# Placement of the ones-column initialisation of the two `vx` value buffers within VectorE's forget-gate prologue

A Trainium2 kernel in raw Bass, reviewed for correctness before it was run.

## The reference

~~~python
import jax
import jax.numpy as jnp
from jax import lax
import numpy as np
D_MODEL = 1024
BATCH = 1
SEQ = 1024
DEPTH = 1
DEC_BATCH = 8
DEC_SEQ = 1
PAST_LEN = 1024
PAGE_SIZE = 128
N_META = 16
BLOCK = 128
FOX_HEADS = 8
FOX_DH = 64
FOX_W = FOX_HEADS * FOX_DH
GLA_HEADS = 4
GLA_DK = 64
GLA_DV = 128
GLA_K = GLA_HEADS * GLA_DK
GLA_V = GLA_HEADS * GLA_DV
GLA_RANK = 16
GLA_TAU = 16.0
D_FF = ((-(-8 * D_MODEL // 3) + 255) // 256) * 256
LN_EPS = 1e-5
NORM_EPS = 1e-6
NEG_INF = -1e30
ALPHA = (2.0 * DEPTH) ** 0.25
BETA = (8.0 * DEPTH) ** -0.25
IN_SPLITS = (FOX_W, FOX_W, FOX_W, FOX_HEADS, GLA_K, GLA_K, GLA_V, GLA_V, GLA_RANK, D_MODEL, D_MODEL)
N_IN = sum(IN_SPLITS)
kernel_name = 'fox_gla_hybrid_step'
def _layer_norm(x, g, b):
    xf = x.astype(jnp.float32)
    mu = jnp.mean(xf, axis=-1, keepdims=True)
    var = jnp.mean(jnp.square(xf - mu), axis=-1, keepdims=True)
    y = (xf - mu) * lax.rsqrt(var + LN_EPS) * g.astype(jnp.float32) + b.astype(jnp.float32)
    return y.astype(x.dtype)
def _project_in(x, w_in, b_f, w_a2, b_a):
    lead = x.shape[:-1]
    idx = np.cumsum(IN_SPLITS)[:-1].tolist()
    qa, ka, va, fa, qb, kb, vb, rb, alr, ga, gb = jnp.split(x @ w_in, idx, axis=-1)
    heads = lambda t, h: t.reshape(*lead, h, t.shape[-1] // h)
    lf = jax.nn.log_sigmoid((fa + b_f).astype(jnp.float32))
    lg = jax.nn.log_sigmoid((alr @ w_a2 + b_a).astype(jnp.float32)) / GLA_TAU
    return (heads(qa, FOX_HEADS), heads(ka, FOX_HEADS), heads(va, FOX_HEADS), lf,
            heads(qb, GLA_HEADS) * (GLA_DK ** -0.5), heads(kb, GLA_HEADS), heads(vb, GLA_HEADS),
            heads(lg, GLA_HEADS), rb, ga, gb)
def _fox_prompt(q, k, v, lf):
    b, l, h, dh = q.shape
    pad = (-l) % BLOCK
    lp = l + pad
    nb = lp // BLOCK
    pw = ((0, 0), (pad, 0), (0, 0), (0, 0))
    q, k, v = jnp.pad(q, pw), jnp.pad(k, pw), jnp.pad(v, pw)
    c = jnp.cumsum(jnp.pad(lf, pw[:3]), axis=1)
    c_keys = c.transpose(0, 2, 1)
    pos = jnp.arange(lp)
    q_blocks = q.reshape(b, nb, BLOCK, h, dh).transpose(1, 0, 2, 3, 4)
    c_blocks = c.reshape(b, nb, BLOCK, h).transpose(1, 0, 3, 2)
    p_blocks = pos.reshape(nb, BLOCK)
    scale = dh ** -0.5
    def block(args):
        qi, ci, pi = args
        s = jnp.einsum('bqhd,bkhd->bhqk', qi, k).astype(jnp.float32) * scale
        s = s + ci[..., None] - c_keys[:, :, None, :]
        mask = (pos[None, :] <= pi[:, None]) & (pos[None, :] >= pad)
        s = jnp.where(mask, s, NEG_INF)
        p = jax.nn.softmax(s, axis=-1).astype(v.dtype)
        return jnp.einsum('bhqk,bkhd->bqhd', p, v)
    o = lax.map(block, (q_blocks, c_blocks, p_blocks))
    return o.transpose(1, 0, 2, 3, 4).reshape(b, lp, h, dh)[:, pad:]
def _fox_sample(q, k, v, lf, ck, cv, clf, page_table):
    b, t, h, dh = q.shape
    k_all = jnp.concatenate([ck[page_table].reshape(b, -1, h, dh), k.astype(ck.dtype)], axis=1)
    v_all = jnp.concatenate([cv[page_table].reshape(b, -1, h, dh), v.astype(cv.dtype)], axis=1)
    lf_all = jnp.concatenate([clf[page_table].reshape(b, -1, h).astype(jnp.float32), lf], axis=1)
    past = k_all.shape[1] - t
    c = jnp.cumsum(lf_all, axis=1).transpose(0, 2, 1)
    s = jnp.einsum('bqhd,bkhd->bhqk', q, k_all.astype(q.dtype)).astype(jnp.float32) * dh ** -0.5
    s = s + c[:, :, past:, None] - c[:, :, None, :]
    kpos = jnp.arange(past + t)
    qpos = past + jnp.arange(t)
    s = jnp.where(kpos[None, :] <= qpos[:, None], s, NEG_INF)
    p = jax.nn.softmax(s, axis=-1).astype(v_all.dtype)
    return jnp.einsum('bhqk,bkhd->bqhd', p, v_all)
def _gla_prompt(q, k, v, lg):
    b, l, h, dk = q.shape
    dv = v.shape[-1]
    pad = (-l) % BLOCK
    lp = l + pad
    nc = lp // BLOCK
    pw = ((0, 0), (pad, 0), (0, 0), (0, 0))
    def chunks(t):
        t = jnp.pad(t.astype(jnp.float32), pw)
        return t.reshape(b, nc, BLOCK, h, t.shape[-1]).transpose(1, 0, 3, 2, 4)
    causal = jnp.tril(jnp.ones((BLOCK, BLOCK), dtype=bool))
    def step(state, inp):
        qc, kc, vc, gc = inp
        bc = jnp.cumsum(gc, axis=2)
        diff = bc[:, :, :, None, :] - bc[:, :, None, :, :]
        decay = jnp.exp(jnp.where(causal[:, :, None], diff, -jnp.inf))
        scores = jnp.einsum('bhtsd,bhsd->bhts', qc[:, :, :, None, :] * decay, kc)
        o = (jnp.einsum('bhts,bhsv->bhtv', scores, vc)
             + jnp.einsum('bhtd,bhdv->bhtv', qc * jnp.exp(bc), state))
        b_last = bc[:, :, -1:, :]
        k_dec = kc * jnp.exp(b_last - bc)
        state = (jnp.exp(b_last[:, :, 0, :])[..., None] * state
                 + jnp.einsum('bhsd,bhsv->bhdv', k_dec, vc))
        return state, o
    s0 = jnp.zeros((b, h, dk, dv), jnp.float32)
    s_fin, o = lax.scan(step, s0, (chunks(q), chunks(k), chunks(v), chunks(lg)))
    o = o.transpose(1, 0, 3, 2, 4).reshape(b, lp, h, dv)[:, pad:]
    return o, s_fin
def _gla_sample(q, k, v, lg, state):
    def step(s, inp):
        qt, kt, vt, gt = inp
        s = jnp.exp(gt)[..., None] * s + kt[..., :, None] * vt[..., None, :]
        return s, jnp.einsum('bhd,bhdv->bhv', qt, s)
    tmaj = lambda t: t.astype(jnp.float32).transpose(1, 0, 2, 3)
    s_new, o = lax.scan(step, state.astype(jnp.float32), (tmaj(q), tmaj(k), tmaj(v), tmaj(lg)))
    return o.transpose(1, 0, 2, 3), s_new
def _merge(x, o_a, o_b, rb, ga, gb, gla_norm_g, w_pa, w_pb, w_o, g, b):
    lead = x.shape[:-1]
    ob = o_b.astype(jnp.float32)
    ob = ob * lax.rsqrt(jnp.mean(jnp.square(ob), axis=-1, keepdims=True) + NORM_EPS) * gla_norm_g.astype(jnp.float32)
    ob = (ob.reshape(*lead, GLA_V) * jax.nn.silu(rb.astype(jnp.float32))).astype(x.dtype)
    y_a = o_a.reshape(*lead, FOX_W).astype(x.dtype) @ w_pa
    y_b = ob @ w_pb
    mixed = jax.nn.sigmoid(ga) * y_a + jax.nn.sigmoid(gb) * y_b
    return _layer_norm(ALPHA * x + mixed @ w_o, g, b)
def _ffn(x, w_gate, w_up, w_down, g, b):
    hdn = jax.nn.silu(x @ w_gate) * (x @ w_up)
    return _layer_norm(ALPHA * x + hdn @ w_down, g, b)
def setup_inputs(seed: int = 0) -> dict:
    key = jax.random.key(seed)
    ks = jax.random.split(key, 24)
    n_pages = PAST_LEN // PAGE_SIZE
    n_used = DEC_BATCH * n_pages
    n_pool = n_used + max(1, n_used // 4)
    nrm = lambda k, shape, s: jax.random.normal(k, shape, jnp.float32) * s
    page_table = jax.random.permutation(ks[5], n_pool)[:n_used].reshape(DEC_BATCH, n_pages).astype(jnp.int32)
    return {
        'x_prompt': nrm(ks[0], (BATCH, SEQ, D_MODEL), 1.0),
        'x_sample': nrm(ks[1], (DEC_BATCH, DEC_SEQ, D_MODEL), 1.0),
        'cache_k': nrm(ks[2], (DEPTH, n_pool, PAGE_SIZE, FOX_HEADS, FOX_DH), 1.0),
        'cache_v': nrm(ks[3], (DEPTH, n_pool, PAGE_SIZE, FOX_HEADS, FOX_DH), 1.0),
        'cache_lf': jax.nn.log_sigmoid(nrm(ks[4], (DEPTH, n_pool, PAGE_SIZE, FOX_HEADS), 1.0)),
        'state_gla': nrm(ks[6], (DEPTH, DEC_BATCH, GLA_HEADS, GLA_DK, GLA_DV), 1.0),
        'page_table': page_table,
        'meta': nrm(ks[7], (N_META, D_MODEL), 1.0),
        'w_in': nrm(ks[8], (DEPTH, D_MODEL, N_IN), D_MODEL ** -0.5),
        'b_f': nrm(ks[9], (DEPTH, FOX_HEADS), 0.1),
        'w_a2': nrm(ks[10], (DEPTH, GLA_RANK, GLA_K), GLA_RANK ** -0.5),
        'b_a': nrm(ks[11], (DEPTH, GLA_K), 0.1),
        'gla_norm_g': 1.0 + nrm(ks[12], (DEPTH, GLA_DV), 0.1),
        'w_pa': nrm(ks[13], (DEPTH, FOX_W, D_MODEL), FOX_W ** -0.5),
        'w_pb': nrm(ks[14], (DEPTH, GLA_V, D_MODEL), GLA_V ** -0.5),
        'w_o': nrm(ks[15], (DEPTH, D_MODEL, D_MODEL), D_MODEL ** -0.5 * BETA),
        'ln1_g': 1.0 + nrm(ks[16], (DEPTH, D_MODEL), 0.1),
        'ln1_b': nrm(ks[17], (DEPTH, D_MODEL), 0.05),
        'w_gate': nrm(ks[18], (DEPTH, D_MODEL, D_FF), D_MODEL ** -0.5),
        'w_up': nrm(ks[19], (DEPTH, D_MODEL, D_FF), D_MODEL ** -0.5),
        'w_down': nrm(ks[20], (DEPTH, D_FF, D_MODEL), D_FF ** -0.5 * BETA),
        'ln2_g': 1.0 + nrm(ks[21], (DEPTH, D_MODEL), 0.1),
        'ln2_b': nrm(ks[22], (DEPTH, D_MODEL), 0.05),
    }
def reference(x_prompt, x_sample, cache_k, cache_v, cache_lf, state_gla, page_table,
              meta, w_in, b_f, w_a2, b_a, gla_norm_g, w_pa, w_pb, w_o, ln1_g, ln1_b,
              w_gate, w_up, w_down, ln2_g, ln2_b):
    bsz = x_prompt.shape[0]
    meta_b = jnp.broadcast_to(meta[None].astype(x_prompt.dtype), (bsz, N_META, D_MODEL))
    hp = jnp.concatenate([meta_b, x_prompt], axis=1)
    hs = x_sample
    kp_rows, vp_rows, lfp_rows, gp_states = [], [], [], []
    ks_rows, vs_rows, lfs_rows, gs_states = [], [], [], []
    for l in range(DEPTH):
        qa, ka, va, lf, qb, kb, vb, lg, rb, ga, gb = _project_in(hp, w_in[l], b_f[l], w_a2[l], b_a[l])
        o_a = _fox_prompt(qa, ka, va, lf)
        o_b, s_fin = _gla_prompt(qb, kb, vb, lg)
        hp = _merge(hp, o_a, o_b, rb, ga, gb, gla_norm_g[l], w_pa[l], w_pb[l], w_o[l], ln1_g[l], ln1_b[l])
        hp = _ffn(hp, w_gate[l], w_up[l], w_down[l], ln2_g[l], ln2_b[l])
        kp_rows.append(ka)
        vp_rows.append(va)
        lfp_rows.append(lf)
        gp_states.append(s_fin)
        qa, ka, va, lf, qb, kb, vb, lg, rb, ga, gb = _project_in(hs, w_in[l], b_f[l], w_a2[l], b_a[l])
        o_a = _fox_sample(qa, ka, va, lf, cache_k[l], cache_v[l], cache_lf[l], page_table)
        o_b, s_new = _gla_sample(qb, kb, vb, lg, state_gla[l])
        hs = _merge(hs, o_a, o_b, rb, ga, gb, gla_norm_g[l], w_pa[l], w_pb[l], w_o[l], ln1_g[l], ln1_b[l])
        hs = _ffn(hs, w_gate[l], w_up[l], w_down[l], ln2_g[l], ln2_b[l])
        ks_rows.append(ka)
        vs_rows.append(va)
        lfs_rows.append(lf)
        gs_states.append(s_new)
    y_prompt = hp[:, N_META:]
    y_sample = hs
    return (y_prompt, y_sample,
            jnp.stack(kp_rows), jnp.stack(vp_rows), jnp.stack(lfp_rows), jnp.stack(gp_states),
            jnp.stack(ks_rows), jnp.stack(vs_rows), jnp.stack(lfs_rows), jnp.stack(gs_states))
_drawn_inputs = setup_inputs
def setup_inputs(seed=0):
    import zlib
    import numpy as np
    out = dict(_drawn_inputs(seed))
    spreads = {}
    factors = {'gla_norm_g': 3.72}
    for name, (base, spread) in spreads.items():
        noise = np.random.default_rng([zlib.crc32(name.encode()), seed]).standard_normal(out[name].shape)
        drawn = base * np.exp(spread * noise) if base else spread * noise
        out[name] = jnp.asarray(drawn.astype(out[name].dtype))
    for name, factor in factors.items():
        out[name] = (out[name] * factor).astype(out[name].dtype)
    return out
~~~

## The kernel before

This version failed with a data race:

~~~text
RaceCondition: Single-core race (core 0)
WRITE(vx0_98) without proper synchronization with prior op READ(fz_70) which is Activation instruction #25, but this WRITE is only synchronized with Activation instructions through #24.
Prior Instruction I-8408 : ACT Activation wait:S[fz_ready]>=3 out=[dt.float32@fe_71_set:[[1048, 8], [1, 1048]]] in=[dt.float32@fz_70_set:[[1048, 8], [1, 1048]], 0, 1, 0] func=ActivationFunctionType.Abs  update:S[fe]++1
Current Instruction I-10589 : DVE Memset wait:S[bank_free7]>=2 out=[dt.float32@vx0_98_set+64:[[1728, 128], [192, 9], [1, 64]]] mode=Const constant=1065353216  update:S[dve_steps]++1
~~~

Parts that the change does not touch are left out, as marked.

~~~python
from contextlib import ExitStack
import numpy as np
import concourse.bass as bass
from concourse import mybir
F32 = mybir.dt.float32
F32R = mybir.dt.float32r
BF16 = mybir.dt.bfloat16
I32 = mybir.dt.int32
ALU = mybir.AluOpType
ACT = mybir.ActivationFunctionType
AX = mybir.AxisListType.X
P = 128
D = 1024
KT = D // P
META, SEQ, NB = 16, 1024, 8
TP = META + SEQ
T = TP + NB
NT = 9
TAIL = TP - 8 * P
CHUNKS = [(0, 352), (352, 352), (704, 344)]
FH, DH = 8, 64
FW = FH * DH
GH, GDK, GDV = 4, 64, 128
GK, GV = GH * GDK, GH * GDV
RANK = 16
TAU = 16.0
DFF = 2816
PAGE, NPAGE = 128, 8
NPOOL = 80
ALPHA = 2.0 ** 0.25
NEG = -1e30
O_FA = 3 * FW
O_QB = O_FA + FH
O_KB = O_QB + GK
O_VB = O_KB + GK
O_RB = O_VB + GV
O_AL = O_RB + GV
O_GA = O_AL + RANK
O_GB = O_GA + D
RING = 3
PAN_QKV = 1
PAN_GLA = PAN_QKV + 12
PAN_MERGE = PAN_GLA + 12
PAN_O = PAN_MERGE + 24
PAN_FFN = PAN_O + 8
FGROUPS = DFF // (2 * P)
PANELS = PAN_FFN + 6 * FGROUPS
ROW_ALR = 32
def width(t):
    return P if t < 8 else TAIL
SEG = 384
SEGS = -(-TP // SEG)
NI = 2 * NT
PER_SEG = SEG // P
GROUPS = 2 * SEGS
# ... lines 56 to 65 left out
TILES = probability_tiles()
NTILE = len(TILES)
TILES_TO = [sum(x[0] <= k for x in TILES) for k in range(GROUPS)]
FIRST = [min(x for x in range(NTILE) if TILES[x][0] == k) for k in range(GROUPS)] + [NTILE]
ITEM_AT = {0: 6, 2: 7, 4: 8, 6: 9, 8: 10, 10: 11, 11: 12, 13: 13, 16: 14, 18: 15, 19: 16, 23: 17}
NEXT_ITEM_AT = {25: 0, 27: 1, 29: 2, 31: 3, 33: 4, 35: 5}
ROWS_AT = {1: 1, 7: 2, 15: 3, 18: 4, 25: 5}
NEXT_ROWS_AT = 32
ST_BANKS, MIX_BANK, LAG, RING_P = [3, 4], 5, 2, 4
STEPS = NTILE
UNITS = [("q", 0), ("q", 1), ("q", 2), ("k", 0), ("k", 1), ("k", 2), ("v", 0), ("kt", 0), ("v", 1), ("kt", 1),
         ("v", 2), ("kt", 2), ("vt", 0), ("vt", 1), ("vt", 2)]
GATE_UNITS = [(m, c) for m in range(3) for c in range(3)]
SLICE = 7
# ... lines 80 to 85 left out
UNIT_DONE = units_done([24 if k in "qkv" else {0: 4, 1: 4, 2: 3 if k == "kt" else 2}[g] for k, g in UNITS])
GATE_DONE = units_done([24] * len(GATE_UNITS))
# ... lines 88 to 105 left out
XT_BANKS = [(2 * t + g) % 8 for t in range(NT) for g in range(2)]
G_LG, G_KTURN, G_VTURN = [6, 7, 6], [6, 7, 6], [[7, 6, 7], [6, 7, 6]]
G_VB, G_OS = [6, 7, 6, 7], 6
FFN_PER = [5, 5, 5, 5, 5, 5, 3, 3]
MEAN_BANKS, SQ_BANKS = [6, 7, 6], [7, 6, 7]
A3, B3 = [0, 1, 2], [3, 4, 5]
OUT_BANKS = [6, 7, 0, 1, 2, 3, 4, 5]
GATE_BANKS = [[4, 5, 6], [7, 4, 5], [6, 7, 4], [5, 6, 7]]
GLA_COLUMNS = [O_RB + P * m for m in range(GH)] \
    + [c for i in range(2) for c in (O_QB + P * i, O_KB + P * i, O_VB + 2 * P * i, O_VB + 2 * P * i + P)]
SILU = ACT.Silu
KV_STORES = 6
def build(nc, IN, OUT):
    es = ExitStack()
    with es:
        sems = {}
        def sem(name):
            if name not in sems:
                sems[name] = es.enter_context(nc.semaphore(name))
# ... lines 125 to 128 left out
        psum = es.enter_context(nc.psum_tensor("psum", [P, 8, 512], F32))
# ... lines 130 to 159 left out
        OHB = top[0]
        oh = keep("oh", [P, 8, T], F32R)
        OLB = top[0]
# ... lines 163 to 165 left out
        HALF = 4 * T * 4
        WA = size([RANK, GK], F32)
        wa2 = nc.alloc_sbuf_tensor_at("wa2", [RANK, GK], F32, offset=R1 + R1N - WA)
        GATED = R1 + R1N - WA - HALF
# ... lines 170 to 183 left out
        LFP = R1 + size([P, T], F32) + 2 * size([NB, FW], F32)
        C_AFTER = LFP + size([P, NB, NPAGE, FH], F32) + size([P, 4, NB], F32) + size([NB, FH], F32)
# ... lines 186 to 194 left out
        a, b = at_a(), at_b()
        vx = [a(f"vx{e}", [P, NT, 3 * DH]) for e in range(2)]
        low = a("low", [P, P])
        identb = a("identb", [P, P], BF16)
# ... lines 199 to 202 left out
        SMALL = 32 * 80
        LFS = GATED - SMALL - 2048
# ... lines 205 to 239 left out
        negc_dram = nc.dram_tensor("negc_scratch", [FH, TP], F32, kind="Internal").ap()
        alr_dram = nc.dram_tensor("alr_scratch", [RANK, T], F32, kind="Internal").ap()
# ... lines 242 to 265 left out
        def _(sp):
# ... lines 267 to 316 left out
            sp.dma_start(alr_dram, alr_early[:, :]).then_inc(sem("alr_stored"), 16)
            sp.wait_ge(sem("negc_ready"), 1)
            sp.dma_start(negc_dram, negc[:, :]).then_inc(sem("negc_stored"), 16)
            sp.wait_ge(sem("negc_stored"), 16)
# ... lines 321 to 332 left out
            def store_pair(j):
# ... lines 334 to 341 left out
                o = OUT["v_prompt"][0, 0].rearrange("t h d -> t (h d)")
                v = vx[j % 2]
                for h in range(2):
                    cols = slice(P * j + DH * h, P * j + DH * h + DH)
                    sp.dma_start(o[0:8 * P, cols].rearrange("(t p) c -> p t c", p=P),
                                 v[:, 0:8, 2 * DH * h:2 * DH * h + DH]).then_inc(sem("kv_stored"), 16)
                    sp.dma_start(o[8 * P:TP, cols],
                                 v[0:TAIL, 8, 2 * DH * h:2 * DH * h + DH]).then_inc(sem("kv_stored"), 16)
            for j in range(4):
                for m in range(3):
# ... lines 352 to 461 left out
        def _(pe):
            B = Banks()
# ... lines 464 to 522 left out
            take(4)
            pe.wait_ge(sem("negc_ready"), 1)
            for t in range(NT):
                w = width(t)
# ... lines 527 to 594 left out
            def scores(p, n, rows_before):
                h, i = divmod(n, NT)
                qh, _, kh, _ = qk[p % 2]
                nq, nk = width(i), min(P * (i + 1), TP)
                rows = slice(DH * h, DH * h + DH)
                if n == 0:
                    n6, n7 = unit_uses(p, 6)
# ... lines 602 to 625 left out
            def tile_scores(g):
                j, x = divmod(g, NTILE)
                k, l, h, t, c0, n, _ = TILES[x]
                qh, ql, kh, kl = qk[j % 2]
                rows, w, b = slice(DH * h, DH * h + DH), width(t), ST_BANKS[g % 2]
                if g >= 2:
                    pe.wait_ge(sem("probs_ready"), g - 1)
# ... lines 633 to 646 left out
            def mix(g):
# ... lines 648 to 656 left out
                pe.wait_ge(sem("probs_ready"), g + 1)
                last = mm(psum[:, MIX_BANK, off:off + n], vx[j % 2][0:w, t, DH * h:DH * h + P],
                          pt[0:w, g % RING_P, 0:n], start=(t == 0), stop=end)
                last.then_inc(sem("mixed_in"), 1)
# ... lines 661 to 901 left out
        def _(act):
            B = Banks()
# ... lines 904 to 947 left out
            def unit(p, u):
# ... lines 949 to 952 left out
                if kind in "qk":
                    filled(b)
                    do((qh if kind == "q" else kh)[:, c0:c0 + cw], psum[:, b, 0:cw], ACT.Copy,
                       scale=DH ** -0.5 if kind == "q" else 1.0).then_inc(sem("qk_high"), 1)
                    B.use(b)
                elif kind == "v":
# ... lines 959 to 965 left out
                else:
                    v = vx[p % 2]
                    if g == 0 and p >= 2:
                        act.wait_ge(sem("kv_stored"), KV_STORES * 16 * (p - 1))
                    filled(b)
                    if g < 2:
                        read(b, do(v[:, 4 * g:4 * g + 4, :].rearrange("p t (b c) -> p t b c", c=DH)[:, :, 0:3:2, :],
                                   bank(b).rearrange("p (t h c) -> p t h c", t=4, h=2), ACT.Copy))
                    else:
                        do(skv[32:32 + NB, P * p:P * p + P], psum[0:NB, b, P:2 * P], ACT.Copy)\
                            .then_inc(sem("sv_ready"), 1)
                        act.wait_ge(sem("sv_ready"), p + 1)
                        read(b, do(v[0:TAIL, 8, :].rearrange("p (b c) -> p b c", c=DH)[:, 0:3:2, :],
                                   psum[0:TAIL, b, 0:P].rearrange("p (h c) -> p h c", h=2), ACT.Copy))
            def gate_unit(i):
# ... lines 981 to 1076 left out
                do(gx[:, 0:TP], gx[:, 0:TP], ACT.Exp, scale=1.0 / TAU).then_inc(sem("decays"), 1)
                act.wait_ge(sem("gl_ready"), i + 1)
                do(gl[:, :, :], gl[:, :, :], ACT.Exp, scale=1.0 / TAU).then_inc(sem("decays"), 1)
                skip(A3 + B3)
                for c, (c0, cw) in enumerate(CHUNKS):
                    filled(A3[c])
                    read(A3[c], do(gvT[:, c0:c0 + cw], psum[:, A3[c], 0:cw], ACT.Copy))
                for g, b in enumerate(G_KTURN):
                    filled(b)
                    if g < 2:
                        ins = do(ke_tok[:, 4 * g:4 * g + 4, :], bank(b).rearrange("p (t c) -> p t c", t=4),
                                 ACT.Copy)
                    else:
                        ins = do(ke_tok[0:TAIL, 8, :], psum[0:TAIL, b, 0:P], ACT.Copy)
                    read(b, ins)
                def values_turned(v):
                    for g, b in enumerate(G_VTURN[v]):
                        filled(b)
                        cols = slice(v * P, (v + 1) * P)
                        if g < 2:
                            ins = do(vb_tok[:, 4 * g:4 * g + 4, cols],
                                     bank(b).rearrange("p (t c) -> p t c", t=4), ACT.Copy)
                        else:
                            do(vs_tok[:, cols], psum[0:NB, b, P:2 * P], ACT.Copy).then_inc(sem("vs_ready"), 1)
                            ins = do(vb_tok[0:TAIL, 8, cols], psum[0:TAIL, b, 0:P], ACT.Copy)
                        read(b, ins)
                v1 = [(b, B.after(b)) for b in B3]
                skip(B3)
                values_turned(0)
                for c, (c0, cw) in enumerate(CHUNKS):
                    b, full = v1[c]
                    act.wait_ge(bank_full[b], full)
                    do(gvT[:, c0:c0 + cw], psum[:, b, 0:cw], ACT.Copy).then_inc(bank_free[b], 1)
                values_turned(1)
                for c in range(NT + 1):
                    if c < NT:
                        skip([2 * (c % 2), 6 + c % 2])
                    if c > 0:
                        q, n = c - 1, width(c - 1)
                        b = 4 + q % 2
                        filled(b)
                        src = psum[:, b, 0:2 * P].rearrange("p (h c) -> p h c", h=2)[:, :, 0:n]
                        do(go[:, :, q * P:q * P + n], src, ACT.Copy).then_inc(sem("go_ready"), 1)
                        read(b, do(gsq[:, :, q * P:q * P + n], src, ACT.Square))
                skip(G_VB)
                filled(G_OS)
                src = psum[:, G_OS:G_OS + 2, 0:NB]
                do(go[:, :, TP:T], src, ACT.Copy).then_inc(sem("go_ready"), 1)
                read(G_OS, do(gsq[:, :, TP:T], src, ACT.Square))
                act.wait_ge(sem("state_ready"), NT * i + NT)
                for hh_ in range(2):
                    rows = slice(64 * hh_, 64 * hh_ + 64)
                    act.dma_start(OUT["gla_prompt"][0, 0, bass.ds(2 * i + hh_, 1), :, :]
                                  .rearrange("h d v -> (h d) v"), stt[rows, :]).then_inc(sem("stt_stored"), 16)
                act.wait_ge(sem("sst_ready"), NB * i + NB)
                for hh_ in range(2):
                    rows = slice(64 * hh_, 64 * hh_ + 64)
                    act.dma_start(OUT["gla_sample"][0][:, bass.ds(2 * i + hh_, 1), :, :]
                                  .rearrange("b h d v -> d (b h) v"), sst[rows, :, :])\
                        .then_inc(sem("sst_stored"), 16)
                for h in range(2):
                    for c, (c0, cw) in enumerate(CHUNKS):
                        b = (A3, B3)[h][c]
                        filled(b)
                        read(b, do(gsq[:, h, c0:c0 + cw], psum[:, b, 0:cw], ACT.Ln, scale=1.0 / GDV,
                                   bias=eps[:, 0:1]))
                for h in range(2):
                    for b in (A3, B3)[h]:
                        settled(b)
                    do(gsq[:, h, :], gsq[:, h, :], ACT.Exp, scale=-0.5).then_inc(sem("root_ready"), 1)
            act.wait_ge(sem("stt_stored"), 64)
            act.wait_ge(sem("sst_stored"), 64)
            act.wait_ge(sem("gated_ready"), 4)
            for h in range(GH):
                do(oh[:, 4 + h, :], gated[:, h, :], ACT.Copy).then_inc(sem("og_high"), 1)
            with act.Fori(0, KT) as m:
                B.loop(m, [2, 2, 2, 2, 2, 2, 0, 0])
                for c, (c0, cw) in enumerate(CHUNKS):
                    filled(A3[c])
                    if c == 0:
                        act.wait_ge(sem("o_split"), 4)
                    read(A3[c], do(mixed[:, bass.ds(m, 1), c0:c0 + cw], psum[:, A3[c]:A3[c] + 1, 0:cw],
                                   ACT.Sigmoid))
                for c, (c0, cw) in enumerate(CHUNKS):
                    filled(B3[c])
                    read(B3[c], do(sgb[:, c0:c0 + cw], psum[:, B3[c], 0:cw], ACT.Sigmoid))
                skip(A3 + B3)
                act.wait_ge(sem("mixed_ready"), 3 * m + 3)
                B.end(KT)
            for c, (c0, cw) in enumerate(CHUNKS):
                for q in range(2):
                    do(oh[:, 4 * q:4 * q + 4, c0:c0 + cw], mixed[:, 4 * q:4 * q + 4, c0:c0 + cw], ACT.Copy)\
                        .then_inc(sem("mixed_high"), 1)
            for m in range(KT):
                skip((A3, B3)[m % 2])
            def norm(tag, eps_col, gain, shift, high):
                skip(MEAN_BANKS)
                def squares(c):
                    c0, cw = CHUNKS[c]
                    act.wait_ge(sem(f"{tag}_dev"), 2 * c + 1)
                    for q in range(2):
                        if q == 1:
                            act.wait_ge(sem(f"{tag}_dev"), 2 * c + 2)
                        do(ysq[:, c % 2, 4 * q:4 * q + 4, 0:cw], mixed[:, 4 * q:4 * q + 4, c0:c0 + cw],
                           ACT.Square).then_inc(sem(f"{tag}_sq"), 1)
                def root(c):
                    c0, cw = CHUNKS[c]
                    b = SQ_BANKS[c]
                    filled(b)
                    ins = do(yrst[:, c0:c0 + cw], psum[:, b, 0:cw], ACT.Sqrt, scale=1.0 / D,
                             bias=eps[:, eps_col:eps_col + 1])
                    read(b, ins)
                def affine(c):
                    c0, cw = CHUNKS[c]
                    for k in range(KT):
                        if k % 4 == 0:
                            act.wait_ge(sem(f"{tag}_norm"), 2 * c + k // 4 + 1)
                        do(mixed[:, k, c0:c0 + cw], mixed[:, k, c0:c0 + cw], ACT.Identity,
                           scale=lnp[:, gain, k:k + 1], bias=lnp[:, shift, k:k + 1]).then_inc(sem(f"{tag}_aff"), 1)
                    if high:
                        for q in range(2):
                            act.wait_ge(sem(f"{tag}_aff"), KT * c + 4 * q + 4)
                            do(xh[:, 4 * q:4 * q + 4, c0:c0 + cw], mixed[:, 4 * q:4 * q + 4, c0:c0 + cw],
                               ACT.Copy).then_inc(sem("x1_high"), 1)
                squares(0)
                squares(1)
                root(0)
                squares(2)
                affine(0)
                root(1)
                affine(1)
                root(2)
                affine(2)
            norm("ln1", 1, 0, 1, True)
            act.wait_ge(sem("x1_split"), 6)
            for k in range(KT):
                do(mixed[:, k, :], mixed[:, k, :], ACT.Copy, scale=ALPHA).then_inc(sem("y_scaled"), 1)
            with act.Fori(0, FGROUPS) as g:
                B.loop(g, FFN_PER)
                for u in range(2):
                    for c, (c0, cw) in enumerate(CHUNKS):
                        filled(A3[c])
                        read(A3[c], do(sg[:, u, c0:c0 + cw], psum[:, A3[c], 0:cw], SILU))
                    skip(B3)
                    for c, (c0, cw) in enumerate(CHUNKS):
                        n = 3 * u + c
                        act.wait_ge(sem("hidden"), 6 * g + n + 1)
                        do(hh[:, u, c0:c0 + cw], hf[:, n % 2, 0:cw], ACT.Copy).then_inc(sem("hidden_high"), 1)
                for c in range(3):
                    skip(OUT_BANKS)
                B.end(FGROUPS)
            norm("ln2", 1, 2, 3, False)
            y_p, y_s = OUT["y_prompt"][0], OUT["y_sample"][:, 0, :]
            for t in range(NT):
                w = P if t < 8 else NB
                b0, b1 = (2 * t) % 6, (2 * t + 1) % 6
                filled(b0)
                if t >= 2:
                    act.wait_ge(sem(f"y_stored{t % 2}"), 16 * (t // 2))
                read(b0, do(yout[0:w, t % 2, 0:512], psum[0:w, b0, :], ACT.Copy))
                B.use(b1)
                settled(b0)
                settled(b1)
                dst = y_p[t * P:(t + 1) * P, :] if t < 8 else y_s
                act.dma_start(dst, yout[0:w, t % 2, :]).then_inc(sem(f"y_stored{t % 2}"), 16)
            act.wait_ge(sem("y_stored0"), 16 * 5)
            act.wait_ge(sem("y_stored1"), 16 * 4)
            act.wait_ge(sem("lf_stored"), 48)
            act.wait_ge(sem("skv_stored"), 32)
        @block.vector
        def _(dve):
            B = Banks()
            ve = nc.vector
            def filled(b):
                dve.wait_ge(bank_full[b], B.after(b))
            def read(b, ins):
                ins.then_inc(bank_free[b], 1)
                B.use(b)
            def settled(b):
                dve.wait_ge(bank_free[b], B.before(b))
            def skip(banks):
                for b in banks:
                    B.use(b)
            chain = [0]
            def link(ins):
                chain[0] += 1
                ins.then_inc(sem("dve_steps"), 1)
                dve.wait_ge(sem("dve_steps"), chain[0])
            for n in range(2 * NT):
                t, g, b = n // 2, n % 2, XT_BANKS[n]
                rows = P if t < 8 else TAIL + NB
                dve.wait_ge(sem("xh_ready"), n + 1)
                src = bank(b).rearrange("p (k c) -> p k c", k=4)[:, :, 0:rows]
                cols = slice(t * P, t * P + rows)
                read(b, ve.tensor_tensor(xl[:, 4 * g:4 * g + 4, cols], src, f(xh[:, 4 * g:4 * g + 4, cols]),
                                         ALU.subtract))
            skip(A3)
            link(ve.memset(lones[:, :], 1.0))
            for b in range(8):
                settled(b)
            for e in range(2):
                link(ve.memset(vx[e][:, :, DH:2 * DH], 1.0))
            link(ve.memset(nmax[:, :], 0.0))
            dve.wait_ge(sem("fz_ready"), 3)
            link(ve.tensor_scalar(lfT[:, :], fz[:, :], 0.0, None, ALU.min))
            dve.wait_ge(sem("fe"), 3)
            ve.tensor_tensor(lfT[:, :], lfT[:, :], fe[:, :], ALU.subtract).then_inc(sem("lf_ready"), 1)
            dve.wait_ge(sem("lf_ready"), 1)
            ve.tensor_tensor_scan(negc[:, :], lones[:, :], lfT[:, 0:TP], 0.0, ALU.mult, ALU.subtract)\
                .then_inc(sem("negc_ready"), 1)
            filled(3)
            ve.tensor_copy(slf[:, :], psum[0:NB, 3, NT * FH:(NT + 1) * FH]).then_inc(sem("slf_ready"), 1)
            link(ve.tensor_copy(lf_tok[0:TAIL, 8, :], psum[0:TAIL, 3, 8 * FH:9 * FH]))
            read(3, ve.tensor_copy(lf_tok[:, 0:8, :], psum[:, 3, 0:8 * FH].rearrange("p (t h) -> p t h", h=FH)))
            filled(4)
            link(ve.memset(negc_tok[:, 8, :], 0.0))
            link(ve.tensor_copy(negc_tok[0:TAIL, 8, :], psum[0:TAIL, 4, 8 * FH:9 * FH]))
            read(4, ve.tensor_copy(negc_tok[:, 0:8, :], psum[:, 4, 0:8 * FH].rearrange("p (t h) -> p t h", h=FH)))
            settled(4)
            dve.sem_inc(sem("negc_turned"), 1)
            def unit(p, u):
                kind, g = UNITS[u]
                b = unit_bank(len(UNITS) * p + u)
                c0, cw = CHUNKS[g]
                qh, ql, kh, kl = qk[p % 2]
                if kind in "qk":
                    high, lower = (qh, ql) if kind == "q" else (kh, kl)
                    filled(b)
                    dve.wait_ge(sem("qk_high"), 6 * p + u + 1)
                    read(b, ve.scalar_tensor_tensor(
                        out=lower[:, c0:c0 + cw], in0=psum[:, b, 0:cw], scalar=DH ** -0.5 if kind == "q" else 1.0,
                        in1=f(high[:, c0:c0 + cw]), op0=ALU.mult, op1=ALU.subtract))
                elif kind == "kt":
                    if g == 0:
                        if p > 0:
                            dve.wait_ge(sem("kv_stored"), KV_STORES * 16 * p)
                        else:
                            dve.wait_ge(sem("alr_stored"), 16)
                    filled(b)
                    if g < 2:
                        ins = ve.tensor_copy(k_tok[:, 4 * g:4 * g + 4, :],
                                             bank(b).rearrange("p (t c) -> p t c", t=4))
                    else:
                        ve.tensor_copy(skv[0:NB, P * p:P * p + P], psum[0:NB, b, P:2 * P])\
                            .then_inc(sem("stok"), 1)
                        ve.tensor_copy(sq_tok[:, P * p:P * p + P], psum[0:NB, b, 2 * P:3 * P])\
                            .then_inc(sem("stok"), 1)
                        dve.wait_ge(sem("stok"), 2 * p + 2)
                        ins = ve.tensor_copy(k_tok[0:TAIL, 8, :], psum[0:TAIL, b, 0:P])
                    read(b, ins)
                else:
                    B.use(b)
            def maxima(p, n):
                h, i = divmod(n, NT)
                nq, nk = width(i), min(P * (i + 1), TP)
                if n % NT == 0:
                    dve.wait_ge(sem(f"cb_loaded{h}"), 16 * p + 16)
                dve.wait_ge(sem("scores_full"), NI * p + n + 1)
                if p > 0 and n % PER_SEG == 0:
                    dve.wait_ge(sem("rows_full"), GROUPS * (p - 1) + n // PER_SEG + 1)
                s = psum[0:nq, 0:3, :].rearrange("p b c -> p (b c)")[:, 0:nk]
                ve.tensor_tensor_reduce(out=s, in0=s, in1=cb[0:nq, h, 0:nk], scale=-1.0, scalar=3e38,
                                        op0=ALU.add, op1=ALU.min, accum_out=nmax[0:nq, n:n + 1])\
                    .then_inc(sem("scores_read"), 1)
            def max_split(p, k):
                dve.wait_ge(sem("scores_read"), NI * p + PER_SEG * (k + 1))
                cols = slice(PER_SEG * k, PER_SEG * (k + 1))
                ve.tensor_copy(nms[:, cols, 0], nmax[:, cols]).then_inc(sem("max_high"), 1)
                dve.wait_ge(sem("max_high"), GROUPS * p + k + 1)
                ve.tensor_tensor(nms[:, cols, 1], nmax[:, cols], f(nms[:, cols, 0]), ALU.subtract)\
                    .then_inc(sem("max_split"), 1)
            def item(p, n):
                maxima(p, n)
                if n % PER_SEG == PER_SEG - 1:
                    max_split(p, n // PER_SEG)
            def outputs(j, k):
                h, s = divmod(k, SEGS)
                rows, sums, n = slice(DH * h, DH * h + DH), slice(DH - DH * h, 2 * DH - DH * h), \
                    min(SEG, TP - SEG * s)
                dve.wait_ge(sem("o_copied"), GROUPS * j + k + 1)
                ve.reciprocal(rec[rows, 0:n], of[sums, k % 2, 0:n]).then_inc(sem("recip"), 1)
                dve.wait_ge(sem("recip"), GROUPS * j + k + 1)
                ve.tensor_tensor(o32[rows, j, SEG * s:SEG * s + n], of[rows, k % 2, 0:n], rec[rows, 0:n],
                                 ALU.mult).then_inc(sem("o_read"), 1)
            for g in range(-STEPS, 4 * STEPS + LAG + 1):
                j, x = divmod(g, STEPS)
                if 0 <= g < 4 * STEPS and x in ITEM_AT:
                    item(j, ITEM_AT[x])
                if j < 3 and x in NEXT_ITEM_AT:
                    item(j + 1, NEXT_ITEM_AT[x])
                if g >= LAG + 1:
                    j2, x2 = divmod(g - LAG - 1, STEPS)
                    if x2 + 1 in FIRST:
                        outputs(j2, TILES[x2][0])
                if j < 3:
                    for u in range(len(UNITS)):
                        if UNIT_DONE[u] == x:
                            unit(j + 1, u)
                elif j == 3:
                    for i in range(len(GATE_UNITS)):
                        if GATE_DONE[i] == x:
                            B.use(unit_bank(4 * len(UNITS) + i))
            dve.wait_ge(sem("o_read"), GROUPS * 4)
            ve.tensor_copy(later_rows[:, :], low[:, :]).then_inc(sem("o_done"), 1)
            for r in range(4):
                dve.wait_ge(sem("oh_ready"), r + 1)
                ve.tensor_tensor(ol[:, r, 0:TP], o32[:, r, 0:TP], f(oh[:, r, 0:TP]), ALU.subtract)\
                    .then_inc(sem("ol_ready"), 1)
            dve.wait_ge(sem("stok"), 8)
            link(ve.tensor_tensor(sqk[:, :], sq_tok[:, :], skv[0:NB, :], ALU.mult))
            link(ve.tensor_reduce(sself[:, :], sqk[:, :].rearrange("b (h d) -> b h d", d=DH), AX, ALU.add))
            def diagonal(src, n):
                ve.tensor_tensor(dself[:, :, :], src[:, :].unsqueeze(1).to_broadcast([NB, NB, FH]),
                                 ident[0:NB, 0:NB].unsqueeze(2).to_broadcast([NB, NB, FH]), ALU.mult)\
                    .then_inc(sem("dself_ready"), 1)
                dve.wait_ge(sem("dself_ready"), n)
            diagonal(sself, 1)
            dve.wait_ge(sem("lf_loaded"), 16 * NB * NPAGE)
            link(ve.memset(lfs[:, :, :, :], 0.0))
            for p in reversed(range(NPAGE - 1)):
                link(ve.tensor_tensor(lfs[:, :, p, :], lfs[:, :, p + 1, :], lfp[:, :, p + 1, :], ALU.add))
            ve.sem_inc(sem("lfs_ready"), 1)
            filled(2)
            read(2, ve.tensor_copy(sbc[:, :, :], psum[:, 2, 0:64].rearrange("q (b h) -> q b h", b=NB)))
            settled(2)
            diagonal(slf, 2)
            for n in range(NB):
                b = n % 2
                dve.wait_ge(sem(f"kv_loaded{n % 2}"), 16 * NPAGE * (n // 2 + 1))
                filled(b)
                k = kv[n % 2][:, :, :]
                read(b, ve.tensor_tensor(k, k, bank(b).unsqueeze(1).to_broadcast([P, NPAGE, FW]), ALU.mult))
                settled(b)
                ve.tensor_reduce(ss[:, n, :, :], k.rearrange("q p (h d) -> q p h d", d=DH), AX, ALU.add)\
                    .then_inc(sem("kv_used"), 1)
            skip(GATE_BANKS[3])
            dve.wait_ge(sem("kv_used"), NB)
            filled(3)
            whole = ss[:, :, :, :].rearrange("q b p h -> q (b p h)")
            read(3, ve.tensor_tensor(whole, whole, bank(3), ALU.add))
            settled(3)
            link(ve.tensor_reduce(mx[:, :, :], ss[:, :, :, :].rearrange("q b p h -> q b h p"), AX, ALU.max))
            ve.tensor_tensor(mx[:, :, :], mx[:, :, :], sbc[:, :, :], ALU.max).then_inc(sem("mx_ready"), 1)
            filled(4)
            read(4, ve.tensor_reduce(mcol[:, :], psum[0:64, 4, 0:P], AX, ALU.max))
            settled(4)
            ve.tensor_scalar(dmx[:, :], ident[0:64, 0:64], mcol[:, 0:1], None, ALU.mult)\
                .then_inc(sem("dmx_ready"), 1)
            filled(5)
            read(5, ve.tensor_copy(mbc[:, :, :], psum[:, 5, 0:64].rearrange("q (b h) -> q b h", b=NB)))
            settled(5)
            ve.tensor_tensor(spr[:, :, :], sbc[:, :, :], mbc[:, :, :], ALU.subtract).then_inc(sem("sdiff_ready"), 1)
            ve.tensor_tensor(ss[:, :, :, :], ss[:, :, :, :],
                             mbc[:, :, :].unsqueeze(2).to_broadcast([P, NB, NPAGE, FH]), ALU.subtract)\
                .then_inc(sem("sdiff_ready"), 1)
            filled(6)
            read(6, ve.tensor_reduce(den[:, :, :], bank(6).rearrange("q (b p h) -> q b h p", b=NB, p=NPAGE),
                                     AX, ALU.add))
            settled(6)
            dve.wait_ge(sem("sprobs_ready"), 2)
            link(ve.tensor_tensor(den[:, :, :], den[:, :, :], spr[:, :, :], ALU.add))
            link(ve.reciprocal(den[:, :, :], den[:, :, :]))
            for n in range(NB):
                b = n % 2
                filled(b)
                if n < NB - 2:
                    dve.sem_inc(sem("kv_used"), 1)
                read(b, ve.tensor_tensor(own_v[b][:, :].rearrange("h (g d) -> h g d", d=DH),
                                         psum[0:FH, b, :].rearrange("h (g d) -> h g d", d=DH),
                                         ident[0:FH, 0:FH].unsqueeze(2).to_broadcast([FH, FH, DH]), ALU.mult))
            dve.wait_ge(sem("svT_ready"), 4)
            filled(7)
            for hh_ in range(2):
                rows = slice(64 * hh_, 64 * hh_ + 64)
                own = spr[rows, :, :].rearrange("q b (m e) -> q e m b", e=2)[:, hh_, :, :]
                dd = den[rows, :, :].rearrange("q b (m e) -> q e m b", e=2)[:, hh_, :, :]
                po = psum[rows, 7, 0:4 * NB].rearrange("q (m b) -> q m b", m=4)
                o = onum[rows, :, :]
                link(ve.tensor_tensor(o, own, svT[rows, :, :], ALU.mult))
                if hh_ == 0:
                    link(ve.tensor_tensor(o, po, o, ALU.add))
                else:
                    read(7, ve.tensor_tensor(o, po, o, ALU.add))
                    settled(7)
                link(ve.tensor_tensor(o, o, dd, ALU.mult))
            link(ve.tensor_copy(oh[:, 0:4, TP:T], onum[:, :, :]))
            ve.tensor_tensor(ol[:, 0:4, TP:T], onum[:, :, :], f(oh[:, 0:4, TP:T]), ALU.subtract)\
                .then_inc(sem("samples_done"), 1)
            dve.wait_ge(sem("samples_done"), 1)
            dve.wait_ge(sem("skv_stored"), 32)
            steps = [0]
            def step(ins):
                steps[0] += 1
                ins.then_inc(sem("gla_steps"), 1)
                dve.wait_ge(sem("gla_steps"), steps[0])
            link(ve.memset(stp[:, :, :, :], 0.0))
            for i in range(2):
                ve.tensor_copy(wai[:, :], wa2[:, bass.ds(P * i, P)]).then_inc(sem("wai_ready"), 1)
                ve.tensor_copy(bai[:, :], bac[:, bass.ds(i, 1)]).then_inc(sem("wai_ready"), 1)
                dve.wait_ge(sem("wai_ready"), 2 * i + 2)
                for c, b in enumerate(G_LG):
                    c0, cw = CHUNKS[c]
                    filled(b)
                    dve.wait_ge(sem("gy_abs"), 3 * i + c + 1)
                    read(b, ve.tensor_scalar(gx[:, c0:c0 + cw], psum[:, b, 0:cw], bai[:, 0:1], 0.0,
                                             ALU.add, ALU.min))
                settled(6)
                settled(7)
                dve.wait_ge(sem("gy_ln"), 2 * i + 2)
                ve.tensor_tensor(gx[:, :], gx[:, :], gy[:, :], ALU.subtract).then_inc(sem("lg_ready"), 1)
                dve.wait_ge(sem("lg_ready"), i + 1)
# ... lines 1488 to 1732 left out
_OUTS = [("y_prompt", (1, SEQ, D)), ("y_sample", (NB, 1, D)),
         ("k_prompt", (1, 1, TP, FH, DH)), ("v_prompt", (1, 1, TP, FH, DH)), ("lf_prompt", (1, 1, TP, FH)),
         ("gla_prompt", (1, 1, GH, GDK, GDV)),
         ("k_sample", (1, NB, 1, FH, DH)), ("v_sample", (1, NB, 1, FH, DH)), ("lf_sample", (1, NB, 1, FH)),
         ("gla_sample", (1, NB, GH, GDK, GDV))]
def kernel(**inputs):
# ... lines 1739 to 1743 left out
    for name in inputs:
        a = _np.ascontiguousarray(inputs[name])
        arrays[f"in_{name}"] = a
        ins[name] = nc.dram_tensor(f"in_{name}", a.shape, mybir.dt.from_np(a.dtype), kind="ExternalInput").ap()
    for name, shape in _OUTS:
        outs[name] = nc.dram_tensor(f"out_{name}", shape, F32, kind="ExternalOutput").ap()
# ... lines 1750 to 1753 left out
~~~

## The change

The value buffers `vx[0]` and `vx[1]` hold `[v_h0 | ones | v_h1]`, so one matmul per probability tile yields both the weighted values and the softmax row sums. Their storage is shared with prologue temporaries of the forget gate, `fz` among them. The two memsets of the ones columns therefore move from before the log-sigmoid chain to after the scan that produces `negc`. A wait on `negc_ready` orders them behind the chain's last VectorE step.

~~~diff
--- before.py
+++ after.py
@@ -1273,18 +1273,19 @@
             skip(A3)
             link(ve.memset(lones[:, :], 1.0))
             for b in range(8):
                 settled(b)
-            for e in range(2):
-                link(ve.memset(vx[e][:, :, DH:2 * DH], 1.0))
             link(ve.memset(nmax[:, :], 0.0))
             dve.wait_ge(sem("fz_ready"), 3)
             link(ve.tensor_scalar(lfT[:, :], fz[:, :], 0.0, None, ALU.min))
             dve.wait_ge(sem("fe"), 3)
             ve.tensor_tensor(lfT[:, :], lfT[:, :], fe[:, :], ALU.subtract).then_inc(sem("lf_ready"), 1)
             dve.wait_ge(sem("lf_ready"), 1)
             ve.tensor_tensor_scan(negc[:, :], lones[:, :], lfT[:, 0:TP], 0.0, ALU.mult, ALU.subtract)\
                 .then_inc(sem("negc_ready"), 1)
+            dve.wait_ge(sem("negc_ready"), 1)
+            for e in range(2):
+                link(ve.memset(vx[e][:, :, DH:2 * DH], 1.0))
             filled(3)
             ve.tensor_copy(slf[:, :], psum[0:NB, 3, NT * FH:(NT + 1) * FH]).then_inc(sem("slf_ready"), 1)
             link(ve.tensor_copy(lf_tok[0:TAIL, 8, :], psum[0:TAIL, 3, 8 * FH:9 * FH]))
             read(3, ve.tensor_copy(lf_tok[:, 0:8, :], psum[:, 3, 0:8 * FH].rearrange("p (t h) -> p t h", h=FH)))
~~~

## The check

The check is the build for the chip, then a run in the instruction-level simulator with its race detector on. The run must end, and the outputs must be finite and agree with the reference within bounds. The ways it can end:

A. it passes
B. a data race: two accesses to the same memory (SBUF, PSUM or DRAM) that nothing orders, a PSUM bank conflict among them
C. a semaphore race: a wait that different increments can meet, or an increment or clear that is not ordered with a wait and can change what the wait sees
D. deadlock or hang: instructions wait on each other for ever, whether the build finds the cycle, the simulator stops, or the run times out
E. NaN or inf turns up in an output or on the way
F. wrong values: finite, but they differ from the reference by more than the check allows
G. a read of memory that was never written or still holds another tile's data, or an access out of bounds
H. the build refuses the kernel: no space, an operand or instruction that the hardware rules do not allow, or a check of the builder such as low-precision accumulation
I. the chip stops the program with an error

## The review, before the run

**The reported conflict.** ScalarE instruction #25 (Abs) reads `fz` and writes `fe`. The old memset was ordered only through #24. VectorE now passes `dve.wait_ge(sem("fe"), 3)` first, and #25 itself raises `fe` once ("update:S[fe]++1"), so three increments cover it. VectorE's own read of `fz`, the `ALU.min` step, is a `link` and has completed. The subtract that reads `fe` signals `lf_ready`, which is waited on. The scan's reads of `lones` and `lfT` are closed by the new `dve.wait_ge(sem("negc_ready"), 1)`. The reported pair is ordered, and so is any overlap of `vx` with `fz`, `fe` or `lones`.

**Least trusted place: `lfT` and `negc`.** Both are still read after `negc_ready`. TensorE turns `lfT` into bank 3 and `negc` into bank 4 (`pe.wait_ge(sem("negc_ready"), 1)`). SP runs `sp.dma_start(negc_dram, negc[:, :])`. The memsets stand before `filled(3)` and `filled(4)` and wait for neither reader nor `negc_stored`. If `vx` covers either tensor, this is a race.

The sizes make that possible. Each `vx` takes 9·192·4 = 6912 bytes per partition, 13824 for the pair. A `[8, 1048]` fp32 temporary takes 4192. If `fz` and `fe` start the region and the others follow, `vx1` reaches the third and part of the fourth.

The offsets are not shown. Two points speak against the overlap. The old order wrote `lfT` and `negc` after the memset, which would have spoilt the ones on any overlap. Also, `lones` is filled before the `settled(b)` loop while `vx` was filled after it, which suggests a different area for the longer-lived scan tensors. This is inference only.

**`alr_early`.** SP reads it by DMA. The first `kt` unit waits for `alr_stored` before writing `k_tok`, but no `vx` write does. The layout therefore seems to place it under `k_tok`.

**Memset against ScalarE's value writes.** Columns 0:64 and 128:192 are written by the `vt` units, and 64:128 by the memset, so the elements are disjoint. Order also seems to exist. VectorE drains the q and k unit banks only after both linked memsets, and the six q/k units come before the first `vt` unit on what look like banks 6 and 7 (`unit_uses(p, 6)`, `n6, n7`). Reuse of those banks then carries the order through TensorE.

**Memset against `mix`.** TensorE reads `vx[j % 2][0:w, t, DH * h:DH * h + P]` after `probs_ready`. The probabilities depend on VectorE's maxima, which follow the memsets in VectorE order with a wait on each memset. Safe.

**Counts.** `link` counts as it emits. Five links occurred before the scan; now three do, and two follow it. The total is unchanged and each wait matches its own step. `negc_ready` rises once and is waited on at 1 by VectorE, TensorE and SP. No bank use moves, so `B` stays aligned.

**Deadlock.** The new wait is on VectorE's own earlier scan. The two strided memsets of 576 elements only delay `filled(3)`. No cycle is added.

**Shapes and values.** Head 0 reads columns 0:128, giving output in rows 0:64 and sums in 64:128. Head 1 reads 64:192, with the two swapped. `outputs` uses `sums = slice(DH - DH * h, 2 * DH - DH * h)`, which agrees. The stores take columns `2 * DH * h`, also consistent. `KV_STORES = 6` fits two key DMAs plus the four value DMAs shown. ScalarE's wait of 96·(p−1) from p = 2 covers pair p−2.

**Uninitialised reads.** Tile 8 is filled only to 16 partitions by ScalarE, and `mix` reads `0:w` with w = 16.

**Remaining exposure.** The earlier run stopped in the prologue, so it proves nothing about the attention, sample, GLA and FFN phases. What is shown of them is consistent.

Chances: A 0.52, B 0.29, C 0.02, D 0.03, E 0.02, F 0.07, G 0.03, H 0.01, I 0.01.

Forecast: A

## The result

The version failed with a data race.

~~~text
RaceCondition: Single-core race (core 0)
WRITE(vx1_99) without proper synchronization with prior op READ(lfT_72) which is PE instruction #145, but this WRITE is only synchronized with PE instructions through #144.
Prior Instruction I-2539 :  PE Matmult wait:S[lf_ready]>=1 out=[dt.float32@psum_set+1536:[[4096, 128], [1, 8]]] in=[dt.float32@ident_54_set:[[128, 8], [1, 8]], dt.float32@lfT_72_set:[[1048, 8], [1, 128]]] start_tensor_calc=True stop_tensor_calc=True is_transpose=True tile_size=(32, 128) tile_position=(0, 0) 
Current Instruction I-10601 : DVE Memset wait:S[dve_steps]>=4 out=[dt.float32@vx1_99_set+64:[[1728, 128], [192, 9], [1, 64]]] mode=Const constant=1065353216  update:S[dve_steps]++1
~~~

## The repair

A later version passed the same check. Against the failing version:

~~~diff
--- before.py
+++ after.py
@@ -1276,26 +1276,25 @@
                 settled(b)
             link(ve.memset(nmax[:, :], 0.0))
             dve.wait_ge(sem("fz_ready"), 3)
             link(ve.tensor_scalar(lfT[:, :], fz[:, :], 0.0, None, ALU.min))
             dve.wait_ge(sem("fe"), 3)
             ve.tensor_tensor(lfT[:, :], lfT[:, :], fe[:, :], ALU.subtract).then_inc(sem("lf_ready"), 1)
             dve.wait_ge(sem("lf_ready"), 1)
             ve.tensor_tensor_scan(negc[:, :], lones[:, :], lfT[:, 0:TP], 0.0, ALU.mult, ALU.subtract)\
                 .then_inc(sem("negc_ready"), 1)
-            dve.wait_ge(sem("negc_ready"), 1)
-            for e in range(2):
-                link(ve.memset(vx[e][:, :, DH:2 * DH], 1.0))
             filled(3)
             ve.tensor_copy(slf[:, :], psum[0:NB, 3, NT * FH:(NT + 1) * FH]).then_inc(sem("slf_ready"), 1)
             link(ve.tensor_copy(lf_tok[0:TAIL, 8, :], psum[0:TAIL, 3, 8 * FH:9 * FH]))
             read(3, ve.tensor_copy(lf_tok[:, 0:8, :], psum[:, 3, 0:8 * FH].rearrange("p (t h) -> p t h", h=FH)))
             filled(4)
+            for e in range(2):
+                link(ve.memset(vx[e][:, :, DH:2 * DH], 1.0))
             link(ve.memset(negc_tok[:, 8, :], 0.0))
             link(ve.tensor_copy(negc_tok[0:TAIL, 8, :], psum[0:TAIL, 4, 8 * FH:9 * FH]))
             read(4, ve.tensor_copy(negc_tok[:, 0:8, :], psum[:, 4, 0:8 * FH].rearrange("p (t h) -> p t h", h=FH)))
             settled(4)
             dve.sem_inc(sem("negc_turned"), 1)
             def unit(p, u):
                 kind, g = UNITS[u]
                 b = unit_bank(len(UNITS) * p + u)
                 c0, cw = CHUNKS[g]
@@ -1349,18 +1348,20 @@
             def item(p, n):
                 maxima(p, n)
                 if n % PER_SEG == PER_SEG - 1:
                     max_split(p, n // PER_SEG)
             def outputs(j, k):
                 h, s = divmod(k, SEGS)
                 rows, sums, n = slice(DH * h, DH * h + DH), slice(DH - DH * h, 2 * DH - DH * h), \
                     min(SEG, TP - SEG * s)
                 dve.wait_ge(sem("o_copied"), GROUPS * j + k + 1)
+                if GROUPS * j + k > 0:
+                    dve.wait_ge(sem("o_read"), GROUPS * j + k)
                 ve.reciprocal(rec[rows, 0:n], of[sums, k % 2, 0:n]).then_inc(sem("recip"), 1)
                 dve.wait_ge(sem("recip"), GROUPS * j + k + 1)
                 ve.tensor_tensor(o32[rows, j, SEG * s:SEG * s + n], of[rows, k % 2, 0:n], rec[rows, 0:n],
                                  ALU.mult).then_inc(sem("o_read"), 1)
             for g in range(-STEPS, 4 * STEPS + LAG + 1):
                 j, x = divmod(g, STEPS)
                 if 0 <= g < 4 * STEPS and x in ITEM_AT:
                     item(j, ITEM_AT[x])
                 if j < 3 and x in NEXT_ITEM_AT:
~~~

## Which parts matter

Each of these was run through the same check:

- only the part of the repair at lines 1285 to 1287 (from `dve.wait_ge(sem("negc_ready"), 1)`) of the failing version: read memory that it had not written, or went out of bounds ("RuntimeError: Attempt to read data for sbuf tensor vx0_98 (id: 55) accessed memory that's potentially conflicting with /   - xlast_69 (line 141, ")
- only the part of the repair at lines 1293 to 1293 (from `link(ve.memset(negc_tok[:, 8, :], 0.0))`) of the failing version: failed with a data race, as before
- only the part of the repair at lines 1358 to 1358 (from `ve.reciprocal(rec[rows, 0:n], of[sums, k % 2, 0:n]).then_inc(sem("reci`) of the failing version: failed with a data race, as before
- the repair without its part at lines 1285 to 1287 (from `dve.wait_ge(sem("negc_ready"), 1)`) of the failing version: failed with a data race, as before
- the repair without its part at lines 1293 to 1293 (from `link(ve.memset(negc_tok[:, 8, :], 0.0))`) of the failing version: read memory that it had not written, or went out of bounds ("RuntimeError: Attempt to read data for sbuf tensor vx0_98 (id: 55) accessed memory that's potentially conflicting with /   - xlast_69 (line 141, ")
- the repair without its part at lines 1358 to 1358 (from `ve.reciprocal(rec[rows, 0:n], of[sums, k % 2, 0:n]).then_inc(sem("reci`) of the failing version: failed with a data race ("RaceCondition: Single-core race (core 0) / WRITE(rec_104) without proper synchronization with prior op READ(rec_104) which is DVE instruction #311, but this WRITE is only synchronized with DVE instructions through #310. / Prior Instruction I-11080 : DVE TensorTensor wait:S[recip]>=22 out=[dt.float32@o32_97_set+271432:[[4192, 64], [1, 384]]] in=[dt.float32@of_107_set+49536:[[768, 64], [1, 384]], dt.float32@rec_104_set+24576:[[384, 64], [1, 384]]] op=AluOpType.mult  update:S[o_read]++1")

## Why

The fault is the place of the two memsets. In the failing version they come directly after `dve.wait_ge(sem("negc_ready"), 1)`. That wait shows only that VectorE's own scan has finished reading `lfT`. It says nothing about TensorE, which also reads `lfT`.

The order of events follows from the code and the message. VectorE subtracts `fe` into `lfT` and raises `lf_ready`. TensorE, whose flagged transpose waits for `S[lf_ready]>=1`, may then start its transposes of `lfT`. VectorE meanwhile runs the scan, waits on `negc_ready`, and writes the ones into `vx0` and `vx1`.

The first wait on TensorE's result is `filled(3)`, which stands after the memsets. Nothing therefore orders the write behind the read.

The message fits this. The write waits for `S[dve_steps]>=4`. The links before it are `lones`, `nmax`, `ALU.min` and the `vx0` memset, which make four, so the flagged one is `vx1`. The prior read is a TensorE transpose into `psum_set+1536`. Since 1536 = 3·512, that is the start of bank 3, which VectorE later copies to `lf_tok`. VectorE is synchronised with TensorE through #144, and the read is #145.

The message also shows that `vx1` shares bytes with `lfT`. The earlier message showed the same for `vx0` and `fz`.

The deletion at 1285 to 1287 and the insertion at 1293 together move the memsets behind `filled(4)`. By then `filled(3)` and `filled(4)` have both passed, so the turns of `lfT` and `negc` are complete. The storage is written after these TensorE reads, and the run with the memsets moved no longer reports the race on `lfT`.

The runs show that both halves are needed:
- Without the deletion at 1285 to 1287, the early memsets remain and the race is as before.
- With the deletion but without the insertion at 1293, no ones are written, and a read of `vx0` finds memory that may still belong to `xlast`.

The dropped `negc_ready` wait was not run alone. It would be redundant at the new place, because TensorE waits on it before filling bank 4.

The `o_read` wait has nothing to do with the reported race. Alone it leaves that race as before. It removes a second race in `outputs`, which both versions contain and which the first one hid.

With the memsets moved but this wait left out, the run fails on `rec`. The prior instruction waits for `recip` 22. With `GROUPS` = 6 that is j = 3, k = 3, on rows 64:128. The next call, k = 4, has the same `h`, so its `ve.reciprocal(rec[rows, 0:n], ...)` writes the same rows. It waits only for `o_copied`, not for the multiply that reads `rec`. The new wait supplies that order.

The evidence does not settle the exact offsets. It also does not settle whether `negc` lies under `vx`, nor why earlier `outputs` calls were not flagged. Memsets placed between `filled(3)` and `filled(4)` might be enough for `lfT` (not run).

## On a chip

The overview page of the Trainium skill says that engines run in parallel and that unsynchronised access to the same memory is a real hazard, so a late TensorE transpose could read 1.0 in place of `lfT` and give wrong `lf` values. Whether TensorE would in fact be that late, behind a scan and one memset, depends on timing that nothing shown measures. For the second race, on `rec` within VectorE, nothing shown says whether the chip would go wrong.

## The review in hindsight

The review named the cause and then set it aside. It wrote that the memsets "stand before `filled(3)` and `filled(4)` and wait for neither reader nor `negc_stored`", and worked out that, on one assumed layout, `vx1` "reaches the third and part of the fourth" temporary.

The step that went wrong is "The old order wrote `lfT` and `negc` after the memset, which would have spoilt the ones on any overlap." This assumed the old order was sound. The old version had failed, and its run stopped at the `vx0` memset, so the ones were never tested.

The printed code also undercut the argument. The old memset came before the `ALU.min` step that reads `fz`, and the tool had just shown `vx0` and `fz` to overlap. The old order already put a memset over a temporary that was still to be read, so it was no evidence that the other temporaries were clear of `vx`. The second point rested on where `lones` is filled, which is no evidence about `lfT`. The layout lines were left out, so the overlap itself could not be read off. The missing wait could.

The review also checked `outputs` only for its slices. There, `ve.reciprocal(rec[rows, 0:n], ...)` writes a single `rec` buffer that the previous call's multiply reads, on the same rows when `h` is unchanged, and no line shown in `outputs` waits on `o_read`. That missing wait was visible in the code, though whether other lines supplied the order was not.

## What to carry to other kernels

When a write is moved because its storage is shared, list every earlier access to every tensor that may lie under it, on all engines and DMA queues, and check that the write is ordered behind each of them. A wait on the writing engine's own step does not by itself cover another engine's read. Do not use the order in a version that failed its check as proof that two buffers are disjoint. A race report may name one conflict of several, so check single scratch buffers reused on one engine as well: here a race on `rec` stood behind the first.
